# Two-layer decoder trunk: mixed attention, a dense layer, eight-expert routing

A Trainium2 kernel in Tile, and a series of changes to it. Each change is traced through the code, then its result is given.

`trunk` keeps the activations transposed in `xT` and runs two layers: a `mixer` followed by `dense` in layer 0, and a `mixer` followed by `moe` in layer 1. Most weight products split their float32 operands into `hi` and `lo` parts and sum three products in PSUM; `Small` multiplies float32 directly. In `moe` a `ring` of 14 fixed weight buffers is filled on the sync queue before a branch on expert 0's token count, and each arm then runs all eight experts as `Large` (128 token slots) or `Small` (64). Each expert goes through `up`, `mid`, `down` and `scatter`, staggered so that one expert's scatter falls into the next one's first groups, and a loop handles the tokens beyond an expert's slots. Waits are derived from the recorded accesses of each tile, and a tile's slot is released only after all of its accessors.

## The kernel

This version passes the check below. Parts that the changes do not touch are left out, as marked.

~~~python
import math
from contextlib import ExitStack
import numpy as np
import concourse.bass as bass
import concourse.tile as tile
from concourse import mybir
F32 = mybir.dt.float32
F32R = mybir.dt.float32r
I32 = mybir.dt.int32
AF = mybir.ActivationFunctionType
OP = mybir.AluOpType
AX = mybir.AxisListType
P = 128
D = 1024
KT = 8
RAWS = 4
SPL = 3
SPLM = 1
RAWM = 2
QTAG = (("pj", "dn", "ns"), ("dn", "ns", "pj"))
NPE = (4, 4, 0, 2)
S = 256
NT = 2
PIN = 5416
FF = 3584
NE = 8
EPS = 1e-6
NEG = -1e30
MAGIC = 1597463007.0
BIGR = 12582912.0
O_Z, O_B, O_MG = 1536, 2048, 3368
NSA_W = O_MG - O_B
C_B, C_A, C_Q, C_CK, C_CV, C_SK, C_SV, C_WK, C_WV, C_NG = 0, 8, 16, 528, 656, 784, 912, 1040, 1168, 1296
# ... lines 34 to 73 left out
_, COFF = const_table()
NCONST = sum(n for _, n in COFF.values())
def trunk(ctx, tc, A, out, dbg=None, stop=None):
    nc = tc.nc
    dbg = dbg or (lambda name, ap: None)
    pool = lambda name, bufs=1, **k: ctx.enter_context(tc.tile_pool(name=name, bufs=bufs, **k))
# ... lines 80 to 84 left out
    BIG = ("L0", "L0b", "L1", "qk", "ge", "mg0")
    NSA = ("mt", "UU", "taba", "tabb", "tabca", "tabcb", "kT", "zb", "kd", "pr", "pT")
    cur = {}
    def bank(tag, name="ps"):
        if tag == "mi":
            seq["mi"] = seq.get("mi", -1) + 1
            tag = ("no", "pj", "pj")[seq["mi"] % 3]
        return cur["psum"].tile([P, 512], F32, tag=tag, name=name, bufs=cur["bufs"][tag])
    def psum_pool(name, **bufs):
        assert sum(bufs.values()) == 8
        es_ = ExitStack()
        cur["psum"] = es_.enter_context(tc.tile_pool(name=name, bufs=1, space=bass.MemoryType.PSUM))
        cur["bufs"] = bufs
        return es_
    mm = nc.tensor.matmul
    V, SC, G = nc.vector, nc.scalar, nc.gpsimd
    ct = cst.tile([P, NCONST], F32, name="ct")
    NC0 = 2 * P + 64
    nc.scalar.dma_start(ct[:, 0:NC0], A["consts"][:, 0:NC0])
    C = {k: ct[:, o:o + n] for k, (o, n) in COFF.items()}
    ident = C["ident"]
    ones = C["ones"]
    def tr(out_, in_, k=P):
        return nc.tensor.transpose(out_, in_, ident[:k, :k])
    def bc(ap, shape):
        return ap.to_broadcast(shape)
    def rsq(src, n, scale, name, post):
        ha = cst.tile([P, n], F32, tag=f"rsq_a{n}", name=name + "a", bufs=2)
        y = cst.tile([P, n], F32, tag=f"rsq_y{n}", name=name + "y", bufs=2)
        u = cst.tile([P, n], F32, tag=f"rsq_u{n}", name=name + "u", bufs=2)
# ... lines 115 to 130 left out
    ini = es0.enter_context(tc.tile_pool(name="init", bufs=1))
    r1 = ini.tile([P, P], F32, name="r1")
    r2 = ini.tile([P, P], F32, name="r2")
    r3 = ini.tile([P, P], F32, name="r3")
    rc = ini.tile([8, P], F32, name="rc")
    xtok = ini.tile([P, NT, D], F32, name="xtok")
# ... lines 137 to 143 left out
    posi = cst.tile([P, 3], I32, name="posi")
    vb = cst.tile([P, 2, 272], F32, name="vb")
# ... lines 146 to 149 left out
    cols = cst.tile([P, 3, P], F32, name="cols")
    pt = bank("dn", "pcol")
    cact = cst.tile([P, 8], F32, name="cact")
# ... lines 153 to 163 left out
    xT = cst.tile([P, KT, S], F32, name="xT")
    acc = act.tile([P, NT, D], F32, tag="acc", name="acc")
    wr = cst.tile([P, KT, NE], F32, name="wr")
    def slot_raw(name):
        more = cur.get("raw") or []
        i = seq["load"] = seq.get("load", -1) + 1
        i %= RAWS + len(more)
        if i < RAWS:
            return raws.tile([P, 2048], F32, tag="raw", name=name, bufs=RAWS)
        pl_, tag = more[i - RAWS]
        return pl_.tile([P, 2048], F32, tag=tag, name=name, bufs=1)
    def load(src, k, n, name, per=0):
        per = per or min(k, 2048 // n // 4 * 4)
        rs = []
        for k0 in range(0, k, per):
            r = slot_raw(name)
            m = min(per, k - k0)
            r = r[:, :m * n].rearrange("p (k n) -> p k n", k=m)
            nc.sync.dma_start(r, src[:, k0:k0 + m])
            rs.append(r)
        return lambda k_, n_=None: rs[k_ // per][:, k_ % per] if n_ is None else rs[k_ // per][:, k_ % per:k_ % per + n_]
    seq = {"split": 0}
    def split(src, shape, name):
# ... lines 187 to 193 left out
        hi = pl_.tile([P, 1072], F32R, tag="hi" + tag, name=name + "h", bufs=n)
        lo = pl_.tile([P, 1072], F32R, tag="lo" + tag, name=name + "l", bufs=n)
# ... lines 196 to 204 left out
    def mm3(o, w, x, start, stop):
        mm(o, w[0], x[0], start=start, stop=False, skip_group_check=True)
        mm(o, w[0], x[1], start=False, stop=False, skip_group_check=True)
        mm(o, w[1], x[0], start=False, stop=stop, skip_group_check=True)
    modc = [cst.tile([P, 48], F32, name=f"modc{l}") for l in range(2)]
    pend = []
    def ada(l, o, tag="pj", npe=0, turn=False):
        w = load(A["w_ada"][l][:, o:o + 512].rearrange("(k p) n -> p k n", p=P), KT, 512, f"ada{l}_{o}")
        acc = cur["tmp"].tile([P, 512], F32, tag="adacc", name=f"adacc{l}_{o}", bufs=2)
        pa = bank(tag, "pada") if npe else None
        for k in range(KT):
            if k % 4 < npe // 2:
                mm(pa[0:1], cact[:, k:k + 1], w(k), start=k == 0, stop=k == KT - 5 + npe // 2)
            elif k == npe // 2:
                V.tensor_scalar(acc, w(k), cact[:, k:k + 1], None, op0=OP.mult)
            else:
                V.scalar_tensor_tensor(acc, w(k), cact[:, k:k + 1], acc, op0=OP.mult, op1=OP.add)
        flush()
        pend.append((l, o, acc, tag, pa, turn))
    def flush():
# ... lines 225 to 231 left out
        if turn:
            red = cst.tile([P, 16], F32, tag="red", name="red", bufs=2)
            for i in range(2):
                tt = cur["tmp"].tile([P, S], F32, tag="ht", name="adat", bufs=3)
# ... lines 236 to 244 left out
    def norm_start(name, tag="dn", gather=False):
        pss = bank(tag, "pss")
        kept = []
        def add(k):
            sq = cur["tmp"].tile([P, S], F32, tag="ht", name=name + "s", bufs=3)
# ... lines 250 to 263 left out
    def norm_scale(sums, name):
        return rsq(sums[:, 0:NT], 2, 1.0 / D, name + "r", None)
    def norm_bc(r, tag="dn"):
        pb = bank(tag, "pb")
        for t in range(NT):
            tr(pb[:, t * P:(t + 1) * P], bc(r[:, t:t + 1], [P, P]))
        return pb
    def norm_mod(l, which, name, pb, part=None):
        sh, sc_ = (0, 8) if which == 0 else (24, 32)
        w = (n_mix if which == 0 else n_ffn)[:, l * 8:l * 8 + 8]
        if not part:
            cur["am"] = cst.tile([P, 8], F32, tag="am", name=name + "am", bufs=2)
            cur["hx"] = (act.tile([P, KT, S], F32R, tag="hh", name=name + "h"),
                         act.tile([P, KT, S], F32R, tag="hl", name=name + "l"))
# ... lines 278 to 283 left out
        for k in (*ks, None):
            if k is not None:
                s_ = modc[l][:, sh + k:sh + k + 1]
                f = cur["tmp"].tile([P, S], F32, tag="ht", name=name + "f", bufs=3)
# ... lines 288 to 293 left out
        return hh, hl
    def chunk_b(raw, x, c0=0, kk=KT, tag="pj", pb=None, ks=None):
        pb = bank(tag, "pj") if pb is None else pb
        for k4 in ks or range(0, kk, 4):
            hi, lo = split(raw(k4, 4)[:, :, c0:c0 + 256], (4, 256), "w")
            for k in range(4):
                for j in range(2):
                    c = slice(j * P, (j + 1) * P)
                    mm3(pb[:, j * S:(j + 1) * S], (hi[:, k, c], lo[:, k, c]), (x[0][:, k4 + k], x[1][:, k4 + k]),
                        start=(k4 + k == 0 and j == 0), stop=k4 + k == kk - 1)
        return pb
    def chunk_t(pb, raw, x, n, ks):
        for k4 in ks:
            hi, lo = split(raw(k4, 4), (4, n), "wn")
            for k in range(4):
                kt = k4 + k
                for t in range(NT):
                    s = slice(t * P, (t + 1) * P)
                    o = pb[t][:, 0:n]
                    mm(o, x[0][:, kt, s], hi[:, k], start=kt == 0, stop=False)
                    mm(o, x[0][:, kt, s], lo[:, k], start=False, stop=False)
                    mm(o, x[1][:, kt, s], hi[:, k], start=False, stop=kt == KT - 1)
    def win_cols(l, c0, n, k0=0):
        f = load(A["w_in"][l][k0 * P:, c0:c0 + n].rearrange("(k p) n -> p k n", p=P), KT - k0, n, f"win{l}_{c0}")
        return lambda k_, n_=None: f(k_ - k0, n_)
    def win_half(l, c0, n):
        return load(A["w_in"][l][0:D // 2, c0:c0 + n].rearrange("(k p) n -> p k n", p=P), 4, n, f"win{l}_{c0}")
    cs = cst.tile([P, 2, 3, 32], F32, name="cs")
# ... lines 322 to 325 left out
    def tables():
        posf = cst.tile([P, 3], F32, name="posf")
        G.tensor_copy(posf, posi)
        at = cur["tmp"].tile([P, 288], F32, tag="ang", name="ang")
# ... lines 330 to 352 left out
    def rope_tabs(l, mp):
        ta = mp.tile([P, NT, 3, 64], F32, tag="taba", name=f"taba{l}")
        tb = mp.tile([P, NT, 3, 64], F32, tag="tabb", name=f"tabb{l}")
        tca = mp.tile([P, 64], F32, tag="tabca", name=f"tabca{l}")
        tcb = mp.tile([P, 64], F32, tag="tabcb", name=f"tabcb{l}")
        def mk(a, b, w, t):
            for h in range(2):
                G.tensor_tensor(a[:, h * 32:h * 32 + 32], w[:, h * 32:h * 32 + 32], cs[:, 0, t], op=OP.mult)
                G.tensor_tensor(b[:, h * 32:h * 32 + 32], w[:, 32 - h * 32:64 - h * 32], cs[:, 1, t], op=OP.mult)
            G.tensor_scalar(b[:, 0:32], b[:, 0:32], -1.0, None, op0=OP.mult)
# ... lines 363 to 367 left out
    def mixer(l, hx, mp, late, begun=()):
        rd = lambda c0, n: win_cols(l, c0, n)
        es_ = ExitStack()
        mq = es_.enter_context(tc.tile_pool(name="nsa", bufs=1, side="right"))
        T = lambda shape, name, bufs=1, tag=None: (
            big if (tag or name) in BIG else mq if (tag or name) in NSA else mp).tile(
# ... lines 374 to 379 left out
        npk = T([P, NT, 536], "npk")
        def proj(dst, c0, n):
            o0 = O_B + c0 + {id(npb): 0, id(npc): C_CK, id(npk): C_SK}[id(dst)]
            half = o0 in begun
            pb = begun[o0] if half else [bank("pj", "pn") for _ in range(NT)]
            with tc.issue_after(cur["normed"]) if half else ExitStack():
                chunk_t(pb, win_cols(l, o0, n, 4 if half else 0), hx, n, (4,) if half else (0, 4))
            for t in range(NT):
                if dst is npc:
                    for d in range(2):
                        SC.activation(dst[:, t, :, d], pb[t][:, 0:n].rearrange("p (a d) -> p a d", a=4), AF.Copy)
                else:
                    SC.activation(dst[:, t, c0:c0 + n], pb[t][:, 0:n], AF.Copy)
        K_SV, K_WK, K_WV, K_NG = C_SV - C_SK, C_WK - C_SK, C_WV - C_SK, C_NG - C_SK
        proj(npb, 0, 264)
        sg = T([P, NT, 32], "sg")
        def sigm(d, src):
            SC.activation(d, src, AF.Exp, scale=-1.0)
            V.tensor_scalar(d, d, 1.0, None, op0=OP.add)
            V.reciprocal(d, d)
# ... lines 400 to 467 left out
        for a8 in range(2):
            w1s = []
            for kv in range(2):
                w1 = cur["tmp"].tile([P, 512], F32, tag="adacc", name=f"wc1{l}{kv}{a8}", bufs=2)
# ... lines 472 to 557 left out
        for s, src in ((1, kf), (0, qf)):
            for b in range(4):
                sq = cur["tmp"].tile([P, S], F32, tag="ht", name="sq", bufs=3)
# ... lines 561 to 577 left out
        X = bv
        kb = T([P, 4, S], "kb")
        masks = mq.tile([P, 2, P], F32R, tag="masks", name=f"masks{l}")
# ... lines 581 to 593 left out
        UU = T([P, 3, 16, 16], "UU")
# ... lines 595 to 597 left out
        LT = lambda t, hs_: L0[hs_.start // 4][:, :, 0, 0:P] if t == 0 else L1[:, hs_, 0]
# ... lines 599 to 690 left out
        W = T([P, 8, 64], "W", tag="cx")
# ... lines 692 to 724 left out
        for b in range(4):
            sq = cur["tmp"].tile([P, S], F32, tag="ht", name="sq", bufs=3)
# ... lines 727 to 827 left out
        bh = mp.tile([P, 4, S], F32R, tag="qT", name=f"obh{l}")
        bl = mp.tile([P, 4, S], F32R, tag="npk", name=f"obl{l}")
# ... lines 830 to 832 left out
        if l:
            early.append(es1.enter_context(tc.tile_pool(name="early", bufs=1, side="right")))
        def gates(half):
            m_ = T([P, KT, S], f"mg{half}", tag="ge" if half else None)
            for c in range(2):
                raw = rd(O_MG + half * D + c * 512, 512)
                for b in range(0, 4, 2):
                    SC.activation(m_[:, c * 4 + b:c * 4 + b + 2], v2(chunk_b(raw, hx, b * P)), AF.Tanh, scale=0.5)
                late(half * 3 + c)
            return m_
        def outproj(w, x, m_, half):
            for c in range(2):
                cw = slice(c * 512, (c + 1) * 512)
# ... lines 846 to 859 left out
        xhl = big.tile([P, 2, 4, S], F32R, tag="qk", name=f"oa{l}")
# ... lines 861 to 873 left out
        yh = act.tile([P, KT, S], F32R, tag="hh", name=f"yh{l}")
        yl = act.tile([P, KT, S], F32R, tag="hl", name=f"yl{l}")
# ... lines 876 to 880 left out
        if l:
# ... lines 882 to 888 left out
            am = cst.tile([P, 8], F32, tag="am", name="am", bufs=2)
# ... lines 890 to 915 left out
        def part(k):
            mm(pl[0:8, 0:S], wam[:, k], xT[:, k], start=k == 0, stop=k == KT - 1, skip_group_check=True)
        with tc.manual_schedule(engines={mybir.EngineType.PE}):
# ... lines 919 to 928 left out
            for q in range(2):
# ... lines 930 to 934 left out
                if q == 0:
                    for t in range(NT):
                        tr(pl[:, t * 8:t * 8 + 8], lt[:, t * P:(t + 1) * P], 8)
        return add, pl, px, am
    def dense(hx, mp):
        py = [bank(t, "py") for t in ("dn", "dn", "dn", "no")]
        v2 = lambda ps_: ps_.rearrange("p (j s) -> p j s", j=2)
        more = [(0, 5120), (0, 5632)] + [(1, 512 * i) for i in range(12)]
        def up(c):
            cw = slice(c * 256, (c + 1) * 256)
            r1_ = load(A["w1_dense"][0][:, cw].rearrange("(k p) n -> p k n", p=P), KT, 256, f"w1_{c}")
            r3_ = load(A["w3_dense"][0][:, cw].rearrange("(k p) n -> p k n", p=P), KT, 256, f"w3_{c}")
            return [chunk_b(r_, hx) for r_ in (r1_, r3_)]
        def mid(pb):
            u = mp.tile([P, 2, S], F32, tag="mt", name="u", bufs=2)
            uh = mp.tile([P, 2, S], F32R, tag="pr", name="uh", bufs=2)
            ul = mp.tile([P, 2, S], F32R, tag="pT", name="ul", bufs=2)
            SC.activation(u, v2(pb[0]), AF.Silu)
            V.tensor_tensor(u, u, v2(pb[1]), op=OP.mult)
            SC.activation(uh, u, AF.Copy)
            V.tensor_tensor(ul, u, uh.bitcast(F32), op=OP.subtract)
            return uh, ul
        def down(c, uh, ul):
            r2_ = load(A["w2_dense"][0][c * 256:c * 256 + 256].rearrange("(j p) n -> p j n", p=P), 2, D, f"w2_{c}", 2)
            for j in range(2):
                hi, lo = split(r2_(j), (D,), "w2")
                for k in range(KT):
                    kc = slice(k * P, k * P + P)
                    mm3(py[k // 2][:, (k % 2) * S:(k % 2) * S + S], (hi[:, kc], lo[:, kc]), (uh[:, j], ul[:, j]),
                        start=(c == 0 and j == 0 and k % 2 == 0), stop=(c == 13 and j == 1))
        last = None
        for c in range(14):
# ... lines 967 to 970 left out
            with tc.issue_after(cur["normed"]):
                ada(*more[c], tag="ns", turn=True)
        down(*last)
        flush()
        add = norm_start("n2", "ns")
        for k in range(KT):
            V.scalar_tensor_tensor(xT[:, k], py[k // 2][:, (k % 2) * S:(k % 2) * S + S], modc[0][:, 40 + k:41 + k],
                                   xT[:, k], op0=OP.mult, op1=OP.add)
            add(k)
        return add
    def moe(mp, lg, rf, px, am, manual):
        T = lambda shape, name, dt=F32, bufs=1, tag=None: mp.tile(shape, dt, tag=tag or name, name=name, bufs=bufs)
        v4 = lambda ps_: ps_.rearrange("p (n i) -> p n i", n=4)
        W1, W3, W2 = (A[n][0] for n in ("w1_moe", "w3_moe", "w2_moe"))
        rank = T([P, NT, 8], "rank")
        sel = T([P, NT, 8], "sel")
# ... lines 987 to 994 left out
        V.tensor_scalar(sel, rank, 2.0, None, op0=OP.is_lt)
        def one_hot(slot_e, small=False):
            oneh = T([P, NT, P], "oneh")
            for t in range(NT):
                if small:
                    V.tensor_scalar(oneh[:, t].rearrange("p (a i) -> p a i", a=2), bc(C["iota1"][:, None, 0:64], [P, 2, 64]),
                                    slot_e[:, t:t + 1], None, op0=OP.is_equal)
                else:
                    V.tensor_scalar(oneh[:, t], C["iota1"], slot_e[:, t:t + 1], None, op0=OP.is_equal)
            return oneh
        xr = act.tile([P, NT, D], F32, tag="hh", name="xr")
        for q, t, pt_ in px:
            cur["xr"] = SC.activation(xr[:, t, q * 512:q * 512 + 512], pt_, AF.Copy, scale=rf[:, t:t + 1]).ins
        for q, t, pt_ in px:
            SC.activation(acc[:, t, q * 512:q * 512 + 512], pt_, AF.Copy)
        mi = lambda name: bank("pj", name)
        def hidden():
            seq["ph"] = seq.get("ph", -1) + 1
            return bank(("dn", "dn", "dn", "no")[seq["ph"] % 4], "ph")
        pk = mi("pk")
        mm(pk[:, 0:8], C["upi"], sel[:, 0], start=True, stop=True)
        mm(pk[:, 8:16], ones, sel[:, 0], start=True, stop=False)
        mm(pk[:, 8:16], C["upi"], sel[:, 1], start=False, stop=True)
        mm(pk[:, 16:24], ones, sel[:, 0], start=True, stop=False)
        mm(pk[:, 16:24], ones, sel[:, 1], start=False, stop=True)
        cnt0 = T([P, 1], "cnt0", I32)
        V.tensor_copy(cnt0, pk[:, 16:17])
        slot = T([P, NT, 8], "slot")
        V.tensor_tensor(slot, sel, pk[:, 0:16].rearrange("p (t e) -> p t e", t=NT), op=OP.mult)
        def gathered(oneh, q, f):
            pg = mi("pg")
            for j in range(4):
                k = q * 4 + j
                for t in range(NT):
                    mm(pg[:, j * P:(j + 1) * P], xr[:, t, k * P:(k + 1) * P], oneh[:, t], start=t == 0, stop=t == NT - 1)
            for j in range(4):
                k = q * 4 + j
                V.tensor_scalar(f[j], pg[:, j * P:(j + 1) * P], am[:, k:k + 1], modc[1][:, 24 + k:25 + k],
                                op0=OP.mult, op1=OP.add)
        def gather(oneh, done=None):
            gh = T([P, KT, P], "gh", F32R)
            gl = T([P, KT, P], "gl", F32R)
            for q, (k0, n) in enumerate(((0, 4), (4, 4)) if done is None else ((0, 5), (5, 3))):
                ks = slice(k0, k0 + n)
                if done is None:
                    f = T([P, 4, P], "gf", F32, 2, tag="u")
                    gathered(oneh, q, [f[:, j] for j in range(4)])
                else:
                    f = done[q]
                SC.activation(gh[:, ks], f, AF.Copy)
                V.tensor_tensor(gl[:, ks], f, gh[:, ks].bitcast(F32), op=OP.subtract)
            return gh, gl
        def gather_small(oneh):
            g = T([P, KT, 64], "gs", tag="gh")
            pg = mi("pg")
            for k in range(KT):
                for t in range(NT):
                    mm(pg[:, k * 64:(k + 1) * 64], xr[:, t, k * P:(k + 1) * P], oneh[:, t, 0:64], start=t == 0, stop=t == NT - 1)
            for k in range(KT):
                V.tensor_scalar(g[:, k], pg[:, k * 64:(k + 1) * 64], am[:, k:k + 1], modc[1][:, 24 + k:25 + k],
                                op0=OP.mult, op1=OP.add)
            return [g[:, k] for k in range(KT)]
        def turned(oneh, dt=F32R):
            onet = T([P, S], "onet", dt, 2)
            pt_ = mi("pot")
            for t in range(NT):
                tr(pt_[:, t * P:(t + 1) * P], oneh[:, t])
            SC.activation(onet, pt_[:, 0:S], AF.Copy)
            return onet
        GRP = ((0, 1024), (1024, 1024), (2048, 1024), (3072, 512))
        def blocks(w, e, r0, n, c0, width, get):
            per = 2048 // width
            for i in range(0, n, per):
                r = loaded.pop(0) if loaded else fetch(w, e, r0 + i * P, per, c0, width, get)
                for j in range(per):
                    yield r[:, j]
        def fetch(w, e, a, per, c0, width, get):
            r = get().rearrange("p (k n) -> p k n", k=per)
            nc.sync.dma_start(r, w[bass.ds(e, 1), a:a + per * P, c0:c0 + width].rearrange("e (k p) n -> p (e k) n", p=P))
            return r
        class Large:
            def __init__(self, e, g, get):
                self.e, self.g, self.get, self.u, self.py = e, g, get, {}, None
            def up(self, q):
                c0, width = GRP[q]
                gh, gl = self.g
                self.ph = []
                for w in (W1, W3):
                    pa = [hidden() for _ in range(width // 512)]
                    for k, raw in enumerate(blocks(w, self.e, 0, KT, c0, width, self.get)):
                        cur["lo"] = V
                        hi, lo = split(raw, (width,), "wm")
                        for s_, d_ in ((gh, hi), (gl, hi), (gh, lo)):
                            for i, p_ in enumerate(pa):
                                mm(p_, s_[:, k], d_[:, i * 512:i * 512 + 512], start=k == 0 and d_ is hi and s_ is gh,
                                   stop=k == KT - 1 and d_ is lo)
                    self.ph.append(pa)
            def mid(self, q):
                if q == 0:
                    self.uu = T([P, 2, 8, P], "uu", F32R)
                uh, ul = self.u[q] = self.uu[:, 0], self.uu[:, 1]
                for i, (p1, p3) in enumerate(zip(*self.ph)):
                    u = T([P, 512], "u", F32, 2)
                    SC.activation(u, p1, AF.Silu)
                    V.tensor_tensor(u, u, p3, op=OP.mult)
                    pt_ = mi("put")
                    for j in range(4):
                        tr(pt_[:, j * P:(j + 1) * P], u[:, j * P:(j + 1) * P])
                    b = slice(4 * i, 4 * i + 4)
                    SC.activation(uh[:, b], v4(pt_), AF.Copy)
                    V.tensor_tensor(ul[:, b], v4(pt_), uh[:, b].bitcast(F32), op=OP.subtract)
            def down(self, q):
                c0, width = GRP[q]
                if q == 0:
                    self.py = [bank("ns", "py") for _ in range(2)]
                uh, ul = self.u[q]
                nb = width // P
                for j, raw in enumerate(blocks(W2, self.e, c0, nb, 0, D, self.get)):
                    cur["lo"] = V
                    hi, lo = split(raw, (D,), "w2")
                    for s_, d_ in ((uh, hi), (ul, hi), (uh, lo)):
                        for n, p_ in enumerate(self.py):
                            mm(p_, s_[:, j], d_[:, n * 512:n * 512 + 512], start=q + j == 0 and d_ is hi and s_ is uh,
                               stop=q == 3 and j == nb - 1 and d_ is lo)
            def scatter(self, n, onet, fin):
                y = T([P, 512], "u", F32, 2)
                V.tensor_tensor(y, self.py[n], gfr[n], op=OP.mult)
                yh, yl = T([P, 512], "yh", F32R), T([P, 512], "yl", F32R)
                SC.activation(yh, y, AF.Copy)
                V.tensor_tensor(yl, y, yh.bitcast(F32), op=OP.subtract)
                po = [mi("pso") for t in range(NT)]
                for i, y_ in enumerate((yh, yl)):
                    for t in range(NT):
                        mm(po[t], onet[:, t * P:(t + 1) * P], y_, start=i == 0, stop=i == 1)
                for t in range(NT):
                    fin(t, n, po[t])
        class Small:
            def __init__(self, e, g, get):
                self.e, self.g, self.get, self.u, self.py = e, g, get, {}, None
            def up(self, q):
                c0, width = GRP[q]
                h = width // 2
                self.ph = []
                for w in (W1, W3):
                    p_ = hidden()
                    for k, raw in enumerate(blocks(w, self.e, 0, KT, c0, width, self.get)):
                        for i in range(2):
                            mm(p_[i * 64:i * 64 + 64, 0:h], self.g[k], raw[:, i * h:i * h + h], start=k == 0, stop=k == KT - 1,
                               skip_group_check=True)
                    self.ph.append(p_)
            def mid(self, q):
                h = GRP[q][1] // 2
                nb = h // P
                u = T([P, 512], "u", F32, 2)
                p1, p3 = self.ph
                SC.activation(u[:, 0:h], p1[:, 0:h], AF.Silu)
                V.tensor_tensor(u[:, 0:h], u[:, 0:h], p3[:, 0:h], op=OP.mult)
                pt_ = mi("put")
                for j in range(nb):
                    tr(pt_[:, j * P:(j + 1) * P], u[:, j * P:(j + 1) * P])
                if q == 0:
                    self.uu = T([P, 2, 4, P], "us", tag="uu")
                ut = self.u[q] = self.uu[:, q % 2]
                SC.activation(ut[:, 0:nb], pt_[:, 0:h].rearrange("p (n i) -> p n i", n=nb), AF.Copy)
            def down(self, q):
                c0, width = GRP[q]
                if q == 0:
                    self.py = bank("ns", "py")
                nb = width // P
                for j, raw in enumerate(blocks(W2, self.e, c0, nb, 0, D, self.get)):
                    i, b = divmod(j, nb // 2)
                    for n in range(2):
                        mm(self.py[n * 64:n * 64 + 64], self.u[q][:, b, i * 64:i * 64 + 64], raw[:, n * 512:n * 512 + 512],
                           start=q + j == 0, stop=q == 3 and j == nb - 1, skip_group_check=True)
            def scatter(self, t, onet, fin):
                if t == 0:
                    self.y = T([P, 512], "yh")
                    V.tensor_tensor(self.y, self.py, gf2, op=OP.mult)
                po = [mi("pso") for n in range(2)]
                for n in range(2):
                    r = slice(n * 64, n * 64 + 64)
                    mm(po[n], onet[r, t * P:(t + 1) * P], self.y[r], start=True, stop=True)
                for n in range(2):
                    fin(t, n, po[n])
        gf2 = T([P, 512], "gf2")
        seq["m"] = 0
        cur["spl"] = mp
        ring = ([(big, t, 1) for t in BIG] + [(raws, "raw", RAWS)] * RAWS + [(act, "hl", 1)] + [(early[0], "rawm", RAWM)] * RAWM
                + [(None, xT.rearrange("p k s -> p (k s)"), 1)])
        ring = [tag if pl_ is None else pl_.tile([P, 2048], F32, tag=tag, name=f"m{i}", bufs=n)
                for i, (pl_, tag, n) in enumerate(ring)]
        def tiles():
            i = seq["m"]
            seq["m"] += 1
            return ring[i % len(ring)]
        def add_to(w, done=None):
            def fin(t, n, po):
                d = slice(n * 512, n * 512 + 512)
                V.scalar_tensor_tensor(acc[:, t, d], po, w(t), acc[:, t, d], op0=OP.mult, op1=OP.add)
                if done:
                    done(t, d)
            return fin
        o_ = out.rearrange("o (t p) d -> p (o t) d", p=P)
        def store(t, d):
            (nc.sync if t else nc.scalar).dma_start(o_[:, t, d], acc[:, t, d])
        SMALL = 4
        cnti = T([P, 1], "cnti", I32)
        ordi = T([P, 7], "ordi", I32)
        comb = T([P, NT, 8], "comb")
        late_ = T([P, NT, 8], "late")
        sp = T([P, NT, 7], "sp")
        cp = T([P, NT, 7], "cp")
        cnt = T([P, 8], "cnt")
        oneh = one_hot(slot[:, :, 0])
        g0 = (T([P, 5, P], "g0"), cols)
        g0k = [g0[0][:, k] for k in range(5)] + [g0[1][:, k] for k in range(3)]
        gathered(oneh, 0, g0k[0:4])
        gathered(oneh, 1, g0k[4:8])
        V.tensor_copy(cnt, pk[:, 16:24])
        manual.close()
        loaded = []
        for q in range(2):
            c0, width = GRP[q]
            for w in (W1, W3):
                for i in range(0, KT, 2):
                    if len(loaded) < len(ring):
                        loaded.append(fetch(w, 0, i * P, 2, c0, width, tiles))
        def rest(PLACE):
            r8 = T([P, 8], "r8")
            more, same_ = T([P, 8, 8], "more"), T([P, 8, 8], "same")
            own_, other_ = bc(cnt[:, :, None], [P, 8, 8]), bc(cnt[:, None, :], [P, 8, 8])
            V.tensor_tensor(more, own_, other_, op=OP.is_lt)
            V.tensor_tensor(same_, own_, other_, op=OP.is_equal)
            V.tensor_tensor(same_, same_, before, op=OP.mult)
            V.tensor_tensor(more, more, same_, op=OP.add)
            V.tensor_reduce(r8, more[:, :, 1:8], axis=AX.X, op=OP.add)
            perm = T([P, 7, 7], "perm")
            pe_ = T([P, 7, 7], "pe", tag="same")
            for i, place in enumerate(PLACE):
                V.tensor_scalar(perm[:, i], r8[:, 1:8], float(place), None, op0=OP.is_equal)
            of_ = T([P, 7], "of")
            V.tensor_tensor(pe_, perm, bc(C["iota8"][:, None, 1:8], [P, 7, 7]), op=OP.mult)
            V.tensor_reduce(of_, pe_, axis=AX.X, op=OP.add)
            V.tensor_copy(ordi, of_)
            def sorted_(dst, src):
                for t in range(NT):
                    V.tensor_tensor(pe_, perm, bc(src[:, t, None, 1:8], [P, 7, 7]), op=OP.mult)
                    V.tensor_reduce(dst[:, t], pe_, axis=AX.X, op=OP.add)
            sorted_(sp, slot)
            few = T([P, 8], "few")
            V.tensor_scalar(few, r8, float(SMALL), 64.0, op0=OP.is_ge, op1=OP.mult)
            V.memset(few[:, 0:1], 0.0)
            for t in range(NT):
                V.scalar_tensor_tensor(late_[:, t], slot[:, t], -128.0, few, op0=OP.add, op1=OP.add)
            V.tensor_tensor(cnt, cnt, few, op=OP.add)
            mx_ = T([P, 1], "mx")
            V.tensor_reduce(mx_, cnt, axis=AX.X, op=OP.max)
            V.tensor_copy(cnti, mx_)
            oh = [T([P, NT, 8], f"oh{i}") for i in range(2)]
            m = [T([P, NT], f"m{i}") for i in range(2)]
            wt = T([P, 2, NT], "wt")
            for i in range(2):
                V.tensor_scalar(oh[i], rank, float(i), None, op0=OP.is_equal)
                V.tensor_tensor(comb, lg, oh[i], op=OP.mult)
                V.tensor_reduce(m[i], comb, axis=AX.X, op=OP.add)
            V.tensor_tensor(wt[:, 1], m[1], m[0], op=OP.subtract)
            SC.activation(wt[:, 1], wt[:, 1], AF.Exp)
            V.tensor_scalar(wt[:, 0], wt[:, 1], 1.0, None, op0=OP.add)
            V.reciprocal(wt[:, 0], wt[:, 0])
            V.tensor_tensor(wt[:, 1], wt[:, 1], wt[:, 0], op=OP.mult)
            for i in range(2):
                V.tensor_tensor(oh[i], oh[i], bc(wt[:, i][:, :, None], [P, NT, 8]), op=OP.mult)
            V.tensor_tensor(comb, oh[0], oh[1], op=OP.add)
            dbg("comb", comb)
            sorted_(cp, comb)
            for n in range(2):
                r = slice(n * 64, n * 64 + 64)
                SC.activation(gf2[r], gfr[n][r], AF.Copy)
        weight = lambda i: (lambda t: cp[:, t, i - 1:i] if i else comb[:, t, 0:1])
        def experts(first, PLACE):
            kinds = [first] + [place >= SMALL for place in PLACE]
            oneh = one_hot(slot[:, :, 0], first)
            g = [a[:, 0:64] for a in g0k] if first else gather(oneh, g0)
            prev = None
            for i, small in enumerate(kinds):
                if i == 0:
                    ex = (Small if small else Large)(0, g, tiles)
                else:
                    e = nc.values_load(ordi[0:1, i - 1:i], engines=[mybir.EngineType.SP], min_val=1, max_val=7,
                                       skip_runtime_bounds_check_because="it is the number of one of the experts 1 to 7")
                    ex = (Small if small else Large)(e, g, tiles)
                for q in range(4):
                    ex.up(q)
                    if i + q == 0:
                        onet = turned(oneh, F32 if first else F32R)
                        rest(PLACE)
                    if q == 0:
                        ex.mid(0)
                    if q < 2 and prev:
                        prev.scatter(q, lonet, add_to(weight(i - 1)))
                    if q == 0:
                        continue
                    if q == 3 and i < NE - 1:
                        oneh = one_hot(sp[:, :, i], kinds[i + 1])
                    ex.down(q - 1)
                    ex.mid(q)
                    if q == 3 and i < NE - 1:
                        g = (gather_small if kinds[i + 1] else gather)(oneh)
                        lonet, onet = onet, turned(oneh, F32 if kinds[i + 1] else F32R)
                ex.down(3)
                prev = ex
            for n in range(2):
                prev.scatter(n, onet, add_to(weight(NE - 1), store))
        was, had = dict(seq), list(loaded)
        few0 = nc.values_load(cnt0[0:1, 0:1], min_val=0, max_val=S)
        with tc.If(few0 > 64) as branch:
            experts(False, (4, 0, 1, 5, 2, 3, 6))
        with branch.Else():
            seq.update(was)
            loaded[:] = had
            experts(True, (0, 4, 1, 2, 5, 3, 6))
        mx = nc.values_load(cnti[0:1, 0:1], min_val=0, max_val=S + 64)
        with tc.If(mx > P):
            with tc.For_i(0, NE, 1) as ev:
# ... lines 1319 to 1321 left out
                V.tensor_copy(ec, comb[:, :, bass.ds(ev, 1)].rearrange("p t o -> p (t o)"))
                oneh = one_hot(es_)
                g = gather(oneh)
                onet = turned(oneh)
                ex = Large(ev, g, lambda: raws.tile([P, 2048], F32, tag="raw", name="ro", bufs=RAWS))
                for q in range(4):
# ... lines 1328 to 1330 left out
                for n in range(2):
                    ex.scatter(n, onet, add_to(lambda t: ec[:, t:t + 1]))
            for n in range(2):
                for t in range(NT):
                    store(t, slice(n * 512, n * 512 + 512))
    cur["tmp"] = ini
    cur["raw"] = [(ini, f"more{i}") for i in range(4)]
    def small(part):
        dma = nc.sync.dma_start
# ... lines 1340 to 1354 left out
    def columns(j, r, tag="dn"):
        pt = bank(tag, "pcol")
        tr(pt[:, 0:P], r)
        SC.activation(cols[:, j], pt[:, 0:P], AF.Copy)
    for t in range(NT):
        for q in range(2):
# ... lines 1361 to 1365 left out
    ss = cst.tile([P, NT], F32, name="ss")
    for t in range(NT):
        SC.activation(cur["tmp"].tile([P, D], F32, tag="sqx", name="sqx"), xtok[:, t], AF.Square, accum_out=ss[:, t:t + 1])
    ada(0, 0, npe=NPE[0])
    rx = norm_scale(ss, "hm0")
    columns(0, r1)
    V.tensor_scalar(cols[:, 0, 96:128], cols[:, 0, 96:128], 1.5, None, op0=OP.mult)
    ada(0, 1024, npe=NPE[1])
    pb = norm_bc(rx)
    pbs = ini.tile([P, S], F32, name="pbs")
# ... lines 1376 to 1381 left out
    hx = norm_mod(0, 0, "hm0", pbs, part=0)
    cur["lo"] = G
    begun[O_B] = [bank("ns", "pn") for _ in range(NT)]
    chunk_t(begun[O_B], raw_b, hx, 264, (0,))
    begun[512] = [chunk_b(raw_k, hx, j * P, tag="pj", ks=(0,)) for j in (0, 2)]
    ada(0, 512, "no", npe=NPE[2])
    small(0)
    ada(0, 1536, "dn", npe=NPE[3])
    begun[0] = [chunk_b(raw_q, hx, j * P, tag="dn", ks=(0,)) for j in (0, 2)]
    small(1)
    tables()
    nc.sync.dma_start(ct[:, NC0:], A["consts"][:, NC0:])
    flush()
    cur["lo"] = None
    norm_mod(0, 0, "hm0", pbs, part=1)
    columns(1, r2, "no")
# ... lines 1398 to 1403 left out
    with tc.tile_pool(name="mix", bufs=1) as mp:
        cur["tmp"] = mp
        for l in range(2):
            if l:
                hx = norm_mod(l, 0, f"hm{l}", norm_bc(norm_scale(add.sums, f"hm{l}")))
            def late(i):
                if l == 0:
                    for j in ((0, 1), (2,), (), (3,), (4, 5), ())[i]:
                        ada(0, 2048 + 512 * j)
            add = mixer(l, hx, mp, late, () if l else begun)
            if l:
                add, pl, px, am = add
            dbg(f"xa{l}", xT)
            if stop == f"xa{l}":
                ps1.close()
                return
            if l == 0:
                hx = norm_mod(l, 1, f"hf{l}", norm_bc(norm_scale(add.sums, f"hf{l}")))
                cur["raw"] = [(big, t) for t in BIG]
                with tc.tile_pool(name="dense", bufs=1) as mq:
# ... lines 1424 to 1432 left out
    with tc.tile_pool(name="moe", bufs=1) as mp:
        cur["tmp"] = mp
        moe(mp, lg[:, 0:NT], rf, px, am, manual)
    es1.close()
    ps1.close()
_INS = ["x", "c", "positions", "w_ada", "b_ada", "norm_mix", "norm_ffn", "w_in", "conv_w", "a_log", "dt_bias", "dn_norm",
        "cmp_pos", "w_cmp1", "w_cmp2", "q_norm", "k_norm", "w_oa", "w_ob", "w_out", "w1_dense", "w3_dense", "w2_dense",
        "w_router", "w1_moe", "w3_moe", "w2_moe"]
def kernel(**inputs):
# ... lines 1442 to 1445 left out
    for name in _INS + ["consts"]:
        a = const_table()[0] if name == "consts" else np.ascontiguousarray(inputs[name])
        arrays[f"in_{name}_dram"] = a
        args[name] = nc.dram_tensor(f"in_{name}_dram", a.shape, mybir.dt.from_np(a.dtype), kind="ExternalInput").ap()
    out = nc.dram_tensor("out_0_dram", (1, S, D), F32, kind="ExternalOutput").ap()
# ... lines 1451 to 1455 left out
~~~

## The check

Each version is built for the chip and then run in the instruction-level simulator with its race detector on. The run must end, and the outputs must be finite and agree with the reference within bounds. A version can fail by a data race (a PSUM bank conflict among them), a semaphore race, a deadlock, NaN or inf, wrong values, a read of memory that it has not written, or a refusal by the build. The simulator fills memory that was never written with NaN and refuses most reads of bytes that still belong to an earlier tile. Tile gives a tile its slot at its first write; tiles of one tag take their slots in the order in which the code first writes them, while other ready work may be reordered; a deadlock over slots is found when the kernel is built.

## Change 1, to the kernel above

~~~diff
--- before.py
+++ after.py
@@ -1063,15 +1063,16 @@
             return onet
         GRP = ((0, 1024), (1024, 1024), (2048, 1024), (3072, 512))
         def blocks(w, e, r0, n, c0, width, get):
-            per = 2048 // width
-            for i in range(0, n, per):
-                r = loaded.pop(0) if loaded else fetch(w, e, r0 + i * P, per, c0, width, get)
-                for j in range(per):
+            i = 0
+            while i < n:
+                m, r = loaded.pop(0) if loaded else fetch(w, e, r0 + i * P, 2048 // width, c0, width, get)
+                for j in range(m):
                     yield r[:, j]
+                i += m
         def fetch(w, e, a, per, c0, width, get):
             r = get().rearrange("p (k n) -> p k n", k=per)
             nc.sync.dma_start(r, w[bass.ds(e, 1), a:a + per * P, c0:c0 + width].rearrange("e (k p) n -> p (e k) n", p=P))
-            return r
+            return per, r
         class Large:
             def __init__(self, e, g, get):
                 self.e, self.g, self.get, self.u, self.py = e, g, get, {}, None
@@ -1210,7 +1211,6 @@
         g0k = [g0[0][:, k] for k in range(5)] + [g0[1][:, k] for k in range(3)]
         gathered(oneh, 0, g0k[0:4])
         gathered(oneh, 1, g0k[4:8])
-        V.tensor_copy(cnt, pk[:, 16:24])
         manual.close()
         loaded = []
         for q in range(2):
@@ -1273,6 +1273,12 @@
         weight = lambda i: (lambda t: cp[:, t, i - 1:i] if i else comb[:, t, 0:1])
         def experts(first, PLACE):
             kinds = [first] + [place >= SMALL for place in PLACE]
+            if first:
+                more = [(spl, t, SPL) for t in ("hi", "lo") * SPL] + [(mp, t, SPLM) for t in ("hi2", "lo2") * SPLM]
+                blk = [(w, i * P, GRP[1]) for w in (W1, W3) for i in range(KT)][2 * (len(loaded) - KT):]
+                blk += [(W2, i * P, (0, D)) for i in range(KT)]
+                for (pl_, tag, n), (w, a, (c0, width)) in zip(more, blk):
+                    loaded.append(fetch(w, 0, a, 1, c0, width, lambda: pl_.tile([P, 1072], F32, tag=tag, name="half", bufs=n)[:, 0:1024]))
             oneh = one_hot(slot[:, :, 0], first)
             g = [a[:, 0:64] for a in g0k] if first else gather(oneh, g0)
             prev = None
~~~

The change lets `blocks` take prefetched pieces of differing height, drops a copy into `cnt`, and in the arm with `first` set prefetches more of expert 0's weights into the `hi`, `lo`, `hi2` and `lo2` slots. Two things are to be checked: whether each "half" tile is popped from `loaded` in the order in which `blk` fetched it, and whether `cnt` is written before `rest` reads it.

`loaded` holds 14 two-block pieces: eight for `GRP[0]`, then four of `W1` and two of `W3` for `GRP[1]`. `[2 * (len(loaded) - KT):]` is `[12:]`, so `blk` starts with `W3` blocks 4 to 7 and continues with `W2`. `more` has 6 + 2 slots, so `zip` appends those four blocks and `W2` blocks 0 to 3. `Small` consumes `up(0)`, `up(1)`, `down(0)`, and `i += m` steps over the one-block pieces, so `down(0)` fetches from block 4 on. The pop order matches the fetch order.

`V.tensor_copy(cnt, pk[:, 16:24])` was the write of `cnt` ahead of `rest`; `cnt0` is another tile. In `rest`, `own_` and `other_` are views of `cnt`, and `V.tensor_tensor(more, own_, other_, op=OP.is_lt)` reads them. The write that remains, `V.tensor_tensor(cnt, cnt, few, op=OP.add)`, comes after that read.

Both arms call `rest(PLACE)` at `i + q == 0`, so the read always runs. Pool `moe` opens after `mix` has closed, over bytes of earlier tiles, and the simulator refuses the read. A chip would rank the experts from stale bytes.

Verdict: it reads memory that it has not written, or goes out of bounds.

Result: the version read memory that it had not written, or went out of bounds.

~~~text
RuntimeError: Attempt to read data for sbuf tensor cnt_9957 (id: 1028) accessed memory that's potentially conflicting with
  - cmpb1_7387 (line 373, 
~~~

## Change 2, to the kernel above

This one passes the check and is taken as given; a later change starts from it.

~~~diff
--- before.py
+++ after.py
@@ -1409,7 +1409,7 @@
             def late(i):
                 if l == 0:
                     for j in ((0, 1), (2,), (), (3,), (4, 5), ())[i]:
-                        ada(0, 2048 + 512 * j)
+                        ada(0, 2048 + 512 * j, "ns")
             add = mixer(l, hx, mp, late, () if l else begun)
             if l:
                 add, pl, px, am = add
~~~

## Change 3, to the kernel above

~~~diff
--- before.py
+++ after.py
@@ -1021,26 +1021,21 @@
         V.tensor_copy(cnt0, pk[:, 16:17])
         slot = T([P, NT, 8], "slot")
         V.tensor_tensor(slot, sel, pk[:, 0:16].rearrange("p (t e) -> p t e", t=NT), op=OP.mult)
-        def gathered(oneh, q, f):
-            pg = mi("pg")
-            for j in range(4):
-                k = q * 4 + j
-                for t in range(NT):
-                    mm(pg[:, j * P:(j + 1) * P], xr[:, t, k * P:(k + 1) * P], oneh[:, t], start=t == 0, stop=t == NT - 1)
-            for j in range(4):
-                k = q * 4 + j
-                V.tensor_scalar(f[j], pg[:, j * P:(j + 1) * P], am[:, k:k + 1], modc[1][:, 24 + k:25 + k],
-                                op0=OP.mult, op1=OP.add)
-        def gather(oneh, done=None):
+        def gather(oneh):
             gh = T([P, KT, P], "gh", F32R)
             gl = T([P, KT, P], "gl", F32R)
-            for q, (k0, n) in enumerate(((0, 4), (4, 4)) if done is None else ((0, 5), (5, 3))):
-                ks = slice(k0, k0 + n)
-                if done is None:
-                    f = T([P, 4, P], "gf", F32, 2, tag="u")
-                    gathered(oneh, q, [f[:, j] for j in range(4)])
-                else:
-                    f = done[q]
+            for q in range(2):
+                pg = mi("pg")
+                for j in range(4):
+                    k = q * 4 + j
+                    for t in range(NT):
+                        mm(pg[:, j * P:(j + 1) * P], xr[:, t, k * P:(k + 1) * P], oneh[:, t], start=t == 0, stop=t == NT - 1)
+                f = T([P, 4, P], "gf", F32, 2, tag="u")
+                ks = slice(q * 4, q * 4 + 4)
+                for j in range(4):
+                    k = q * 4 + j
+                    V.tensor_scalar(f[:, j], pg[:, j * P:(j + 1) * P], am[:, k:k + 1], modc[1][:, 24 + k:25 + k],
+                                    op0=OP.mult, op1=OP.add)
                 SC.activation(gh[:, ks], f, AF.Copy)
                 V.tensor_tensor(gl[:, ks], f, gh[:, ks].bitcast(F32), op=OP.subtract)
             return gh, gl
@@ -1053,7 +1048,7 @@
             for k in range(KT):
                 V.tensor_scalar(g[:, k], pg[:, k * 64:(k + 1) * 64], am[:, k:k + 1], modc[1][:, 24 + k:25 + k],
                                 op0=OP.mult, op1=OP.add)
-            return [g[:, k] for k in range(KT)]
+            return g
         def turned(oneh, dt=F32R):
             onet = T([P, S], "onet", dt, 2)
             pt_ = mi("pot")
@@ -1139,7 +1134,7 @@
                     p_ = hidden()
                     for k, raw in enumerate(blocks(w, self.e, 0, KT, c0, width, self.get)):
                         for i in range(2):
-                            mm(p_[i * 64:i * 64 + 64, 0:h], self.g[k], raw[:, i * h:i * h + h], start=k == 0, stop=k == KT - 1,
+                            mm(p_[i * 64:i * 64 + 64, 0:h], self.g[:, k], raw[:, i * h:i * h + h], start=k == 0, stop=k == KT - 1,
                                skip_group_check=True)
                     self.ph.append(p_)
             def mid(self, q):
@@ -1181,12 +1176,13 @@
         cur["spl"] = mp
         ring = ([(big, t, 1) for t in BIG] + [(raws, "raw", RAWS)] * RAWS + [(act, "hl", 1)] + [(early[0], "rawm", RAWM)] * RAWM
                 + [(None, xT.rearrange("p k s -> p (k s)"), 1)])
-        ring = [tag if pl_ is None else pl_.tile([P, 2048], F32, tag=tag, name=f"m{i}", bufs=n)
-                for i, (pl_, tag, n) in enumerate(ring)]
         def tiles():
             i = seq["m"]
             seq["m"] += 1
-            return ring[i % len(ring)]
+            if i == 3:
+                return T([P, 2048], "m3", tag="uu")
+            pl_, tag, n = ring[(i - (i > 3)) % len(ring)]
+            return tag if pl_ is None else pl_.tile([P, 2048], F32, tag=tag, name=f"m{i}", bufs=n)
         def add_to(w, done=None):
             def fin(t, n, po):
                 d = slice(n * 512, n * 512 + 512)
@@ -1205,11 +1201,6 @@
         sp = T([P, NT, 7], "sp")
         cp = T([P, NT, 7], "cp")
         cnt = T([P, 8], "cnt")
-        oneh = one_hot(slot[:, :, 0])
-        g0 = (T([P, 5, P], "g0"), cols)
-        g0k = [g0[0][:, k] for k in range(5)] + [g0[1][:, k] for k in range(3)]
-        gathered(oneh, 0, g0k[0:4])
-        gathered(oneh, 1, g0k[4:8])
         V.tensor_copy(cnt, pk[:, 16:24])
         manual.close()
         loaded = []
@@ -1217,7 +1208,7 @@
             c0, width = GRP[q]
             for w in (W1, W3):
                 for i in range(0, KT, 2):
-                    if len(loaded) < len(ring):
+                    if len(loaded) < len(ring) + 1:
                         loaded.append(fetch(w, 0, i * P, 2, c0, width, tiles))
         def rest(PLACE):
             r8 = T([P, 8], "r8")
@@ -1274,7 +1265,7 @@
         def experts(first, PLACE):
             kinds = [first] + [place >= SMALL for place in PLACE]
             oneh = one_hot(slot[:, :, 0], first)
-            g = [a[:, 0:64] for a in g0k] if first else gather(oneh, g0)
+            g = (gather_small if first else gather)(oneh)
             prev = None
             for i, small in enumerate(kinds):
                 if i == 0:
~~~

The change moves expert 0's gather into the arms of the branch, allocates weight tiles on each call of `tiles` instead of once, and adds a prefetch tile `m3` under tag "uu". Two things are to be checked: whether tiles loaded before the branch can give up their slots inside one arm when both arms read them, and whether `gather_small` yields what `Small.up` indexes as `self.g[:, k]`.

The prefetch stops at 15 pieces: `m0` under `L0`, `m3` under `uu`, the last in `xT`. `had` copies the list and the `Else` arm restores it with `loaded[:] = had`, so every piece is read in both arms. In the first arm `up(0)` pops eight pieces, and `up(1)` pops seven and calls `fetch` for the fourth piece of `W3`. `tiles` then uses `ring[14 % 14]`: a new tile `m15` under `L0`, which has one slot.

That load needs `m0` released. A release depends on all accessors, and one of them sits in the `Else` arm. An arm is scheduled as one unit, so the `Else` arm follows the whole first arm, which cannot end without `m15`. The circle is closed; `L0b` and the following tags repeat it. `Large.mid` closes another: `self.uu` needs the single `uu` slot, held by `m3`. `ex.mid(0)` precedes `ex.up(1)` in the code, so that wait stands first, while the load waits on the sync queue.

`gather_small` returns `g`, a `[P, KT, 64]` tile, and `self.g[:, k]` is `[P, 64]`. The indexing is right, but the slots stop the build.

Verdict: it deadlocks.

Result: the version deadlocked.

~~~text
DeadlockException: Deadlock detected!
Tile m15_10421 (needed by I-10422, InstDMACopy from kernel.py::1068) is waiting for a slot of tag 'L0' of pool 'big' (bufs=1); all of that tag's slots are held by m0_9947.
Tile m16_10445 (needed by I-10446, InstDMACopy from kernel.py::1068) is waiting for a slot of tag 'L0b' of pool 'big' (bufs=1); all of that tag's slots are held by m1_9949.
Tile m17_10467 (needed by I-10468, InstDMACopy from kernel.py::1068) is waiting for a slot of tag 'L1' of pool 'big' (bufs=1); all of that tag's slots are held by m2_9951.
Tile m18_10489 (needed by I-10490, InstDMACopy from kernel.py::1068) is waiting for a slot of tag 'qk' of pool 'big' (bufs=1); all of that tag's slots are held by m4_9955.
[cut]
~~~

## Change 4, to the kernel above

~~~diff
--- before.py
+++ after.py
@@ -1021,26 +1021,21 @@
         V.tensor_copy(cnt0, pk[:, 16:17])
         slot = T([P, NT, 8], "slot")
         V.tensor_tensor(slot, sel, pk[:, 0:16].rearrange("p (t e) -> p t e", t=NT), op=OP.mult)
-        def gathered(oneh, q, f):
-            pg = mi("pg")
-            for j in range(4):
-                k = q * 4 + j
-                for t in range(NT):
-                    mm(pg[:, j * P:(j + 1) * P], xr[:, t, k * P:(k + 1) * P], oneh[:, t], start=t == 0, stop=t == NT - 1)
-            for j in range(4):
-                k = q * 4 + j
-                V.tensor_scalar(f[j], pg[:, j * P:(j + 1) * P], am[:, k:k + 1], modc[1][:, 24 + k:25 + k],
-                                op0=OP.mult, op1=OP.add)
-        def gather(oneh, done=None):
+        def gather(oneh):
             gh = T([P, KT, P], "gh", F32R)
             gl = T([P, KT, P], "gl", F32R)
-            for q, (k0, n) in enumerate(((0, 4), (4, 4)) if done is None else ((0, 5), (5, 3))):
-                ks = slice(k0, k0 + n)
-                if done is None:
-                    f = T([P, 4, P], "gf", F32, 2, tag="u")
-                    gathered(oneh, q, [f[:, j] for j in range(4)])
-                else:
-                    f = done[q]
+            for q in range(2):
+                pg = mi("pg")
+                for j in range(4):
+                    k = q * 4 + j
+                    for t in range(NT):
+                        mm(pg[:, j * P:(j + 1) * P], xr[:, t, k * P:(k + 1) * P], oneh[:, t], start=t == 0, stop=t == NT - 1)
+                f = T([P, 4, P], "gf", F32, 2, tag="u")
+                ks = slice(q * 4, q * 4 + 4)
+                for j in range(4):
+                    k = q * 4 + j
+                    V.tensor_scalar(f[:, j], pg[:, j * P:(j + 1) * P], am[:, k:k + 1], modc[1][:, 24 + k:25 + k],
+                                    op0=OP.mult, op1=OP.add)
                 SC.activation(gh[:, ks], f, AF.Copy)
                 V.tensor_tensor(gl[:, ks], f, gh[:, ks].bitcast(F32), op=OP.subtract)
             return gh, gl
@@ -1053,7 +1048,7 @@
             for k in range(KT):
                 V.tensor_scalar(g[:, k], pg[:, k * 64:(k + 1) * 64], am[:, k:k + 1], modc[1][:, 24 + k:25 + k],
                                 op0=OP.mult, op1=OP.add)
-            return [g[:, k] for k in range(KT)]
+            return g
         def turned(oneh, dt=F32R):
             onet = T([P, S], "onet", dt, 2)
             pt_ = mi("pot")
@@ -1139,7 +1134,7 @@
                     p_ = hidden()
                     for k, raw in enumerate(blocks(w, self.e, 0, KT, c0, width, self.get)):
                         for i in range(2):
-                            mm(p_[i * 64:i * 64 + 64, 0:h], self.g[k], raw[:, i * h:i * h + h], start=k == 0, stop=k == KT - 1,
+                            mm(p_[i * 64:i * 64 + 64, 0:h], self.g[:, k], raw[:, i * h:i * h + h], start=k == 0, stop=k == KT - 1,
                                skip_group_check=True)
                     self.ph.append(p_)
             def mid(self, q):
@@ -1153,7 +1148,7 @@
                 for j in range(nb):
                     tr(pt_[:, j * P:(j + 1) * P], u[:, j * P:(j + 1) * P])
                 if q == 0:
-                    self.uu = T([P, 2, 4, P], "us", tag="uu")
+                    self.uu = uu[:, 0:1024].rearrange("p (a b i) -> p a b i", a=2, b=4)
                 ut = self.u[q] = self.uu[:, q % 2]
                 SC.activation(ut[:, 0:nb], pt_[:, 0:h].rearrange("p (n i) -> p n i", n=nb), AF.Copy)
             def down(self, q):
@@ -1181,12 +1176,13 @@
         cur["spl"] = mp
         ring = ([(big, t, 1) for t in BIG] + [(raws, "raw", RAWS)] * RAWS + [(act, "hl", 1)] + [(early[0], "rawm", RAWM)] * RAWM
                 + [(None, xT.rearrange("p k s -> p (k s)"), 1)])
+        uu = T([P, 2048], "uu")
         ring = [tag if pl_ is None else pl_.tile([P, 2048], F32, tag=tag, name=f"m{i}", bufs=n)
                 for i, (pl_, tag, n) in enumerate(ring)]
         def tiles():
             i = seq["m"]
             seq["m"] += 1
-            return ring[i % len(ring)]
+            return uu if i == 3 else ring[(i - (i > 3)) % len(ring)]
         def add_to(w, done=None):
             def fin(t, n, po):
                 d = slice(n * 512, n * 512 + 512)
@@ -1205,11 +1201,6 @@
         sp = T([P, NT, 7], "sp")
         cp = T([P, NT, 7], "cp")
         cnt = T([P, 8], "cnt")
-        oneh = one_hot(slot[:, :, 0])
-        g0 = (T([P, 5, P], "g0"), cols)
-        g0k = [g0[0][:, k] for k in range(5)] + [g0[1][:, k] for k in range(3)]
-        gathered(oneh, 0, g0k[0:4])
-        gathered(oneh, 1, g0k[4:8])
         V.tensor_copy(cnt, pk[:, 16:24])
         manual.close()
         loaded = []
@@ -1217,7 +1208,7 @@
             c0, width = GRP[q]
             for w in (W1, W3):
                 for i in range(0, KT, 2):
-                    if len(loaded) < len(ring):
+                    if len(loaded) < len(ring) + 1:
                         loaded.append(fetch(w, 0, i * P, 2, c0, width, tiles))
         def rest(PLACE):
             r8 = T([P, 8], "r8")
@@ -1274,7 +1265,7 @@
         def experts(first, PLACE):
             kinds = [first] + [place >= SMALL for place in PLACE]
             oneh = one_hot(slot[:, :, 0], first)
-            g = [a[:, 0:64] for a in g0k] if first else gather(oneh, g0)
+            g = (gather_small if first else gather)(oneh)
             prev = None
             for i, small in enumerate(kinds):
                 if i == 0:
~~~

The change gathers expert 0's tokens inside the arms and adds one fixed tile `uu` that serves as a prefetch buffer and as storage for `Small.mid`. Two things are to be checked: whether the tile that `Large.mid` allocates under tag "uu" can get its slot while the fixed `uu` has later accesses, and whether the fourth load's weights in `uu` are consumed before `Small.mid` overwrites them.

`uu = T([P, 2048], "uu")` and `self.uu = T([P, 2, 8, P], "uu", F32R)` in `Large.mid` share one tag, and `T` gives it `bufs=1`. The fixed tile takes the slot when the fourth load writes it. Its later accesses are the reads in `up(0)` of both arms and, through `uu[:, 0:1024]`, the storage of every `Small`.

The first arm is `experts(False, (4, 0, 1, 5, 2, 3, 6))`: expert 0 is `Large`, the next one `Small`. In `ex.mid(0)`, `SC.activation(uh[:, b], v4(pt_), AF.Copy)` is the first write of the `Large` tile and needs the slot. The fixed tile leaves only after all its accessors, among them the accesses of the `Else` arm. That arm is scheduled after the first arm as a whole. The first arm cannot end, because this write belongs to it. One slot, one holder, and the release lies behind the waiting write: a deadlock.

`uu` holds `W1` blocks 6 and 7 of group 0. In each arm `up(0)` reads them before any `Small.mid`, on the same tile, so the recorded write-after-read orders the overwrite. The data is safe there; the slot decides.

Verdict: it deadlocks.

Result: the version deadlocked.

~~~text
DeadlockException: Deadlock detected!
Tile uu_10256 (needed by I-10265, InstActivation from kernel.py::1099) is waiting for a slot of tag 'uu' (without tag= or offset=, a tile's tag is its name) of pool 'moe' (bufs=1); all of that tag's slots are held by uu_9938.
Tile oneh_11375 (needed by I-11376, InstTensorScalarPtr from kernel.py::1003) is waiting for a slot of tag 'oneh' (without tag= or offset=, a tile's tag is its name) of pool 'moe' (bufs=1); all of that tag's slots are held by oneh_10942.
Tile w2h_10487 (needed by I-10489, InstActivation from kernel.py::201) is waiting for a slot of tag 'hi' of pool 'spl' (bufs=3); all of that tag's slots are held by w2h_10445, w2h_10455, w2h_10466.
[cut]
~~~

## Change 5, to the kernel above

~~~diff
--- before.py
+++ after.py
@@ -1021,26 +1021,21 @@
         V.tensor_copy(cnt0, pk[:, 16:17])
         slot = T([P, NT, 8], "slot")
         V.tensor_tensor(slot, sel, pk[:, 0:16].rearrange("p (t e) -> p t e", t=NT), op=OP.mult)
-        def gathered(oneh, q, f):
-            pg = mi("pg")
-            for j in range(4):
-                k = q * 4 + j
-                for t in range(NT):
-                    mm(pg[:, j * P:(j + 1) * P], xr[:, t, k * P:(k + 1) * P], oneh[:, t], start=t == 0, stop=t == NT - 1)
-            for j in range(4):
-                k = q * 4 + j
-                V.tensor_scalar(f[j], pg[:, j * P:(j + 1) * P], am[:, k:k + 1], modc[1][:, 24 + k:25 + k],
-                                op0=OP.mult, op1=OP.add)
-        def gather(oneh, done=None):
+        def gather(oneh):
             gh = T([P, KT, P], "gh", F32R)
             gl = T([P, KT, P], "gl", F32R)
-            for q, (k0, n) in enumerate(((0, 4), (4, 4)) if done is None else ((0, 5), (5, 3))):
-                ks = slice(k0, k0 + n)
-                if done is None:
-                    f = T([P, 4, P], "gf", F32, 2, tag="u")
-                    gathered(oneh, q, [f[:, j] for j in range(4)])
-                else:
-                    f = done[q]
+            for q in range(2):
+                pg = mi("pg")
+                for j in range(4):
+                    k = q * 4 + j
+                    for t in range(NT):
+                        mm(pg[:, j * P:(j + 1) * P], xr[:, t, k * P:(k + 1) * P], oneh[:, t], start=t == 0, stop=t == NT - 1)
+                f = T([P, 4, P], "gf", F32, 2, tag="u")
+                ks = slice(q * 4, q * 4 + 4)
+                for j in range(4):
+                    k = q * 4 + j
+                    V.tensor_scalar(f[:, j], pg[:, j * P:(j + 1) * P], am[:, k:k + 1], modc[1][:, 24 + k:25 + k],
+                                    op0=OP.mult, op1=OP.add)
                 SC.activation(gh[:, ks], f, AF.Copy)
                 V.tensor_tensor(gl[:, ks], f, gh[:, ks].bitcast(F32), op=OP.subtract)
             return gh, gl
@@ -1053,7 +1048,7 @@
             for k in range(KT):
                 V.tensor_scalar(g[:, k], pg[:, k * 64:(k + 1) * 64], am[:, k:k + 1], modc[1][:, 24 + k:25 + k],
                                 op0=OP.mult, op1=OP.add)
-            return [g[:, k] for k in range(KT)]
+            return g
         def turned(oneh, dt=F32R):
             onet = T([P, S], "onet", dt, 2)
             pt_ = mi("pot")
@@ -1139,7 +1134,7 @@
                     p_ = hidden()
                     for k, raw in enumerate(blocks(w, self.e, 0, KT, c0, width, self.get)):
                         for i in range(2):
-                            mm(p_[i * 64:i * 64 + 64, 0:h], self.g[k], raw[:, i * h:i * h + h], start=k == 0, stop=k == KT - 1,
+                            mm(p_[i * 64:i * 64 + 64, 0:h], self.g[:, k], raw[:, i * h:i * h + h], start=k == 0, stop=k == KT - 1,
                                skip_group_check=True)
                     self.ph.append(p_)
             def mid(self, q):
@@ -1205,11 +1200,6 @@
         sp = T([P, NT, 7], "sp")
         cp = T([P, NT, 7], "cp")
         cnt = T([P, 8], "cnt")
-        oneh = one_hot(slot[:, :, 0])
-        g0 = (T([P, 5, P], "g0"), cols)
-        g0k = [g0[0][:, k] for k in range(5)] + [g0[1][:, k] for k in range(3)]
-        gathered(oneh, 0, g0k[0:4])
-        gathered(oneh, 1, g0k[4:8])
         V.tensor_copy(cnt, pk[:, 16:24])
         manual.close()
         loaded = []
@@ -1274,7 +1264,7 @@
         def experts(first, PLACE):
             kinds = [first] + [place >= SMALL for place in PLACE]
             oneh = one_hot(slot[:, :, 0], first)
-            g = [a[:, 0:64] for a in g0k] if first else gather(oneh, g0)
+            g = (gather_small if first else gather)(oneh)
             prev = None
             for i, small in enumerate(kinds):
                 if i == 0:
~~~

The change removes the early gather into `g0` and `cols`, so each arm gathers expert 0's tokens itself through `gather` or `gather_small`. Two things are to be checked: whether `xr`, `am` and `slot` still hold their values when the arms gather from them, and whether the `gs` tile under tag "gh" keeps its slot until `Small.up` has read every `self.g[:, k]`.

`xr` is filled from `px` before the branch. Both arms of the kernel above already read `xr` and `am` in the `gather` and `gather_small` calls at `q == 3`, for experts 1 to 7. A slot is released only after all accessors, so both tiles stay held through the arms. `rest` only reads `slot`, in `sorted_(sp, slot)` and as the input of `late_`. `one_hot(slot[:, :, 0], first)` already stood inside the arm; with `first` set it compares `iota1` columns 0 to 63 twice, and `gather_small` takes `oneh[:, t, 0:64]`, the same columns as the old slice `a[:, 0:64]`. The gathered values are unchanged.

`gs` occupies the one slot of tag "gh", and `self.g[:, k]` of a `[P, KT, 64]` tile is `[P, 64]`. Its readers are `up(0)` to `up(3)` of that expert. The next tile under the tag is written by the gather at `q == 3`, which stands below `ex.up(q)` and `ex.mid(q)` in the same pass. All reads precede that write in code order, and each such tile lives within one arm, so the slot is released and no circle forms.

Verdict: it passes the check.

Result: the version passed the check.

## Change 6, on top of change 5

~~~diff
--- before.py
+++ after.py
@@ -1086,7 +1086,7 @@
                     self.ph.append(pa)
             def mid(self, q):
                 if q == 0:
-                    self.uu = T([P, 2, 8, P], "uu", F32R)
+                    self.uu = uu.bitcast(F32R).rearrange("p (a b i) -> p a b i", a=2, b=8)
                 uh, ul = self.u[q] = self.uu[:, 0], self.uu[:, 1]
                 for i, (p1, p3) in enumerate(zip(*self.ph)):
                     u = T([P, 512], "u", F32, 2)
@@ -1176,12 +1176,13 @@
         cur["spl"] = mp
         ring = ([(big, t, 1) for t in BIG] + [(raws, "raw", RAWS)] * RAWS + [(act, "hl", 1)] + [(early[0], "rawm", RAWM)] * RAWM
                 + [(None, xT.rearrange("p k s -> p (k s)"), 1)])
+        uu = T([P, 2048], "uu")
         ring = [tag if pl_ is None else pl_.tile([P, 2048], F32, tag=tag, name=f"m{i}", bufs=n)
                 for i, (pl_, tag, n) in enumerate(ring)]
         def tiles():
             i = seq["m"]
             seq["m"] += 1
-            return ring[i % len(ring)]
+            return uu if i == 3 else ring[(i - (i > 3)) % len(ring)]
         def add_to(w, done=None):
             def fin(t, n, po):
                 d = slice(n * 512, n * 512 + 512)
@@ -1207,7 +1208,7 @@
             c0, width = GRP[q]
             for w in (W1, W3):
                 for i in range(0, KT, 2):
-                    if len(loaded) < len(ring):
+                    if len(loaded) < len(ring) + 1:
                         loaded.append(fetch(w, 0, i * P, 2, c0, width, tiles))
         def rest(PLACE):
             r8 = T([P, 8], "r8")
~~~

The change adds one fixed tile `uu`, used as an extra prefetch buffer and, through a bitcast view, as the storage of `Large.mid`. Two things are to be checked: whether the fourth load's weights in `uu` are read before `Large.mid` overwrites them, and whether the `us` tile that `Small.mid` allocates under tag "uu" can get its slot while the fixed `uu` has later accesses.

`tiles` returns `uu` for `i == 3`, so `uu` receives blocks 6 and 7 of `W1` in group 0. Expert 0 reads them in `up(0)`, and the first `Large.mid` of either arm stands after that call. The bitcast view has 2 x 8 x 128 = 2048 elements of the same tile, so the recorded write-after-read holds the overwrite back. The weights are read in time.

`self.uu = T([P, 2, 4, P], "us", tag="uu")` in `Small.mid` is a separate tile under the same tag, and `T` gives the tag one slot. The fixed `uu` holds it from the fourth load. With `(4, 0, 1, 5, 2, 3, 6)` and `SMALL = 4`, the first arm runs expert 0 as `Large`, which needs no new slot, and position 1 as `Small`. There `SC.activation(ut[:, 0:nb], ...)` is the first write of `us` and waits for the slot.

The fixed tile is released after all its accessors, among them `Large.mid` at positions 2, 3, 5 and 6, and the accesses of the `Else` arm. The `Else` arm is scheduled only after the complete first arm, and the first arm contains the waiting write. Neither side can move: a deadlock.

Verdict: it deadlocks.

Result: the version deadlocked.

~~~text
DeadlockException: Deadlock detected!
Tile oneh_12335 (needed by I-12336, InstTensorScalarPtr from kernel.py::1003) is waiting for a slot of tag 'oneh' (without tag= or offset=, a tile's tag is its name) of pool 'moe' (bufs=1); all of that tag's slots are held by oneh_11375.
Tile us_11164 (needed by I-11165, InstActivation from kernel.py::1153) is waiting for a slot of tag 'uu' of pool 'moe' (bufs=1); all of that tag's slots are held by uu_9938.
Tile put_11331 (needed by I-11332, InstMatmult from kernel.py::108) is waiting for a slot of tag 'pj' of pool 'psum' (bufs=2); all of that tag's slots are held by put_11159, put_11260.
If the tiles on a line above must be live at the same time, raise bufs= for their tag or give some of them another tag.
[cut]
~~~

## Change 7, on top of change 2

~~~diff
--- before.py
+++ after.py
@@ -1181,12 +1181,13 @@
         cur["spl"] = mp
         ring = ([(big, t, 1) for t in BIG] + [(raws, "raw", RAWS)] * RAWS + [(act, "hl", 1)] + [(early[0], "rawm", RAWM)] * RAWM
                 + [(None, xT.rearrange("p k s -> p (k s)"), 1)])
-        ring = [tag if pl_ is None else pl_.tile([P, 2048], F32, tag=tag, name=f"m{i}", bufs=n)
-                for i, (pl_, tag, n) in enumerate(ring)]
         def tiles():
             i = seq["m"]
             seq["m"] += 1
-            return ring[i % len(ring)]
+            if i == 3:
+                return T([P, 2048], "m3", tag="uu")
+            pl_, tag, n = ring[(i - (i > 3)) % len(ring)]
+            return tag if pl_ is None else pl_.tile([P, 2048], F32, tag=tag, name=f"m{i}", bufs=n)
         def add_to(w, done=None):
             def fin(t, n, po):
                 d = slice(n * 512, n * 512 + 512)
~~~

The change replaces the weight tiles of `ring`, allocated once, with a new tile at each call of `tiles`, and places the fourth load under tag "uu". Two things are to be checked: whether prefetched tiles read by both arms can be released for new tiles within an arm, and whether `m3` frees the "uu" slot before `mid` first writes `self.uu`.

`len(ring)` is 6 + 4 + 1 + 2 + 1 = 14, so `m0` to `m13` are loaded before the branch, and `loaded[:] = had` hands the same tiles to the `Else` arm. In the first arm `up(0)` takes eight pieces and `up(1)` six. Two fetches remain for `W3`: `i = 14` maps to the `xT` view, overwritten in place, and `i = 15` maps to `ring[0]`, a new tile `m15` under `L0` with one slot. `m0` holds that slot. Its release depends on all accessors, including `up(0)` of the `Else` arm, and each arm is scheduled as one unit, the `Else` arm second. `m15` waits for the second arm, which waits for the arm containing `m15`. The circle is closed.

`m3` is `W1` blocks 6 and 7, read by `up(0)` in both arms, and it sits in the one slot of `uu`. `Large.mid(0)` first writes `self.uu` in the first arm, with the `Else` read of `m3` still ahead, so it waits in the same way. `ex.mid(0)` stands before `ex.up(1)`, so in code order this wait comes first; the load waits separately on the sync queue. Either one deadlocks the build.

Verdict: it deadlocks.

Result: the version deadlocked.

~~~text
DeadlockException: Deadlock detected!
Tile m15_10423 (needed by I-10424, InstDMACopy from kernel.py::1073) is waiting for a slot of tag 'L0' of pool 'big' (bufs=1); all of that tag's slots are held by m0_9977.
Tile m16_10447 (needed by I-10448, InstDMACopy from kernel.py::1073) is waiting for a slot of tag 'L0b' of pool 'big' (bufs=1); all of that tag's slots are held by m1_9979.
Tile m17_10469 (needed by I-10470, InstDMACopy from kernel.py::1073) is waiting for a slot of tag 'L1' of pool 'big' (bufs=1); all of that tag's slots are held by m2_9981.
Tile m18_10491 (needed by I-10492, InstDMACopy from kernel.py::1073) is waiting for a slot of tag 'qk' of pool 'big' (bufs=1); all of that tag's slots are held by m4_9985.
[cut]
~~~
